# A change to a kernel

A Trainium2 kernel in raw Bass. Each change is traced through the code before it is run; then its result is given, and at the end why.

## The inputs

From the reference program:

~~~python
D_MODEL = 1024
BATCH = 1
SEQ = 1024
DEPTH = 2
DEC_BATCH = 8
DEC_SEQ = 1
PAST_LEN = 1024
PAGE_SIZE = 128
N_A_LAYERS = DEPTH // 2
N_B_LAYERS = DEPTH - N_A_LAYERS
D_RNN = D_MODEL
LRU_HEADS = 8
LRU_BLOCK = D_RNN // LRU_HEADS
LRU_CONV_W = 4
LRU_C = 8.0
N_HEADS = 16
HEAD_DIM = 64
N_KV_HEADS = 4
GROUP = N_HEADS // N_KV_HEADS
Q_WIDTH = N_HEADS * HEAD_DIM
L_CMP = 32
D_CMP = 16
CMP_HIDDEN = 128
L_SEL = 64
TOP_N = 8
WINDOW = 512
Q_BLOCK = 128
ROT_DIM = HEAD_DIM // 4
ROPE_THETA = 500000.0
N_KV_SLOTS = 4
D_FF = 3 * D_MODEL
FFN_CONV_W = 3
N_MOD = 6
EPS = 1e-6
NEG_INF = -1e30
FORCED_SCORE = 1e6
kernel_name = 'hawk_nsa_yoco_decode_step'
~~~

The reference program's inputs, by name, type and shape:

~~~text
x_prompt: float32 [1, 1024, 1024]
x_sample: float32 [8, 1, 1024]
c_prompt: float32 [1, 1024]
c_sample: float32 [8, 1024]
cache_nsa_kv: float32 [80, 128, 4, 4, 64]
page_table: int32 [8, 8]
state_nsa_win: float32 [8, 512, 2, 4, 64]
state_lru_h: float32 [1, 8, 1024]
state_lru_conv: float32 [1, 8, 3, 1024]
state_ffn_conv: float32 [2, 8, 2, 6144]
w_mod: float32 [2, 1024, 6144]
b_mod: float32 [2, 6144]
g_norm: float32 [2, 4, 1024]
w_lru_in: float32 [1, 1024, 2048]
b_lru_in: float32 [1, 2048]
w_lru_conv: float32 [1, 4, 1024]
b_lru_conv: float32 [1, 1024]
w_lru_gate: float32 [1, 2, 8, 128, 128]
b_lru_gate: float32 [1, 2, 1024]
lru_lambda: float32 [1, 1024]
w_lru_out: float32 [1, 1024, 1024]
g_kv: float32 [1024]
w_mod_kv: float32 [1024, 2048]
b_mod_kv: float32 [2048]
w_kv: float32 [1024, 1536]
pe_cmp: float32 [2, 32, 64]
w_cmp1: float32 [2, 2048, 128]
b_cmp1: float32 [2, 128]
w_cmp2: float32 [2, 128, 64]
w_nsa_qg: float32 [1, 1024, 1072]
w_nsa_out: float32 [1, 1024, 1024]
w_ffn_in: float32 [2, 1024, 6144]
w_ffn_conv: float32 [2, 3, 6144]
b_ffn_conv: float32 [2, 6144]
w_ffn_out: float32 [2, 3072, 1024]
~~~

## The kernel

This version passes the check below. Parts that the changes do not touch are left out, as marked.

~~~python
import numpy as np
import concourse.bass as bass
from concourse import mybir
F32 = mybir.dt.float32
F32R = mybir.dt.float32r
I32 = mybir.dt.int32
ALU = mybir.AluOpType
ACT = mybir.ActivationFunctionType
AXX = mybir.AxisListType.X
ds = bass.ds
P = 128
D = 1024
# ... lines 13 to 27 left out
QT = NPR // P
# ... lines 29 to 39 left out
for _n, _w in _names:
    VC[_n] = _at
# ... lines 42 to 44 left out
PLACE = {slot: n for n, slot in enumerate(SLOTS)}
# ... lines 46 to 54 left out
def after(eng, sem, count):
    if not (isinstance(count, int) and count <= 0):
        eng.wait_ge(sem, count)
# ... lines 58 to 64 left out
def build(nc, a, o):
    base = 16512
    at = [base]
    def sb(name, shape, dt=F32, offset=None):
        size = 4 * int(np.prod(shape[1:]))
        if offset is None:
# ... lines 71 to 94 left out
    mark, dmark, pmark = misc[0:1, 3:4], misc[0:1, 4:5], misc[0:1, 5:6]
# ... lines 96 to 131 left out
    def norm_bufs(region):
        return pack([(f"{n}_{region}", [P, TOK], F32) for n in ("sq0", "sq1", "t0", "t1", "h0", "h1")], region)
# ... lines 134 to 146 left out
    VT = [kvbuf("v_sel", [P, QT, 256], F32, 49152), kvbuf("v_win", [P, QT, 256], F32, 57344)]
# ... lines 148 to 156 left out
    selm = awbuf("selm", [P, 4, QT, 16])
    gtok = awbuf("gtok", [P, QT, 48])
# ... lines 159 to 165 left out
    RING = 32
    ring = [kvbuf(f"ring{h}", [P, RING * P], F32, 32768 * h) for h in range(2)]
    pbuf = [kvbuf(f"pbuf{i}", [P, NPR], F32, 4096 * i) for i in range(2)]
    C = pack([("w1k", [P, 16, P], F32), ("w1v", [P, 16, P], F32), ("w2", [P, 2, 64], F32), ("pe", [P, 64], F32),
              ("hid", [P, 2, 4, 64], F32), ("kc", [P, 2, 2, 64], F32), ("vc", [P, 2, P], F32),
              ("cadd", [P, QT, 64], F32), ("cmul", [P, QT, 64], F32), ("m1", [P, QT, 16], F32), ("m2", [P, QT, 16], F32),
# ... lines 172 to 175 left out
    OC = view("oc", 2, [P, KT, TOK])
# ... lines 177 to 187 left out
    def run_of(start, limit, items):
        off = start
        out = []
        for n, shape, dt in items:
            out.append(sb(n, shape, dt, offset=off))
# ... lines 193 to 208 left out
    PA = nc.alloc_psum_tensor("PA", [P, NCH, 512], F32).ap()
    PB = nc.alloc_psum_tensor("PB", [P, NCH, 512], F32).ap()
    PC = nc.alloc_psum_tensor("PC", [P, 512], F32).ap()
    PD = nc.alloc_psum_tensor("PD", [P, 512], F32).ap()
    PS = [PA, PB]
    S = {}
    def sem(n):
        if n not in S:
            S[n] = nc.alloc_semaphore(n)
        return S[n]
# ... lines 219 to 228 left out
    def rows_of(pe, landed, bank, cs=csil, tiles=mt, loaded="mt_in"):
        pe.wait_ge(sem(loaded), landed)
        for k in range(KT):
            q = 32 * (k % 4)
            mm = pe.matmul(bank[q:q + 32, 0:2 * P].rearrange("p (e n) -> p e n", n=P), cs[:, NC * k:NC * k + 32],
                           tiles[:, :, k * P:(k + 1) * P], start=(k < 4), stop=(k >= 4), skip_group_check=True)
# ... lines 235 to 250 left out
    def row_out(act, p, bank, rows=mr):
        act.wait_ge(sem("md_rows"), p + 1)
        after(act, sem("md_fold"), p)
        act.activation(rows, bank[:, 0:2 * P].rearrange("p (e n) -> p e n", n=P), ACT.Copy).then_inc(sem("md_ev"), 1)
    def add_bias(dve, d0, n, src, folded):
        t = d0 + FIRST
        dst = modT[:, t:t + n, :] if isinstance(d0, int) else modT[:, ds(t, n), :]
        bias = vec[:, t:t + n] if isinstance(d0, int) else vec[:, ds(t, n)]
        dve.wait_ge(sem("md_fold"), folded)
        dve.tensor_tensor(dst, src.rearrange("p (q c) -> p q c", c=NC), bias.unsqueeze(2).broadcast_to([P, n, NC]),
# ... lines 261 to 267 left out
    def mod_load(sp, p, tiles=mt):
        after(sp, sem("md_rows"), p)
        t = p * 2 + FIRST
        src = a["mw"][t:t + 2] if isinstance(p, int) else a["mw"][ds(t, 2)]
        sp.dma_start(tiles, src.rearrange("t p n -> p t n")).then_inc(sem("mt_in"), 16)
# ... lines 273 to 292 left out
    def sq_of(n, k):
        r = ACC[n]
        return NB[r][f"sq{k % 2}_{r}"] if k else NB[r][f"t0_{r}"]
# ... lines 296 to 305 left out
    def warm(pe, bank, products):
        for _ in range(products):
            pe.matmul(bank[:, 0:P], ident, ident, start=True, stop=True, skip_group_check=True)
    def stats(pe, n, evicted):
# ... lines 310 to 318 left out
        if n < 7:
            after(pe, sem("md_add"), 9 if n == 1 else 0)
# ... lines 321 to 334 left out
    def ffn_act(act, l):
        E0, D0, t0 = FFN_EV[l], FFN_DONE[l], (T_FFN0, T_FFN1)[l]
        act.wait_ge(sem("x_spill"), (64, 192)[l])
        def pair(c, p, mod):
            n = c * PAIRS + (p + FT * l)
            for b, u in enumerate(("ua", "ub")):
# ... lines 341 to 346 left out
                after(act, sem("conv_done"), n * 2 - (1 - b))
                act.activation(c3(F[u][:, 2:2 + WIDE]), PS[(D0 + b) % 2][:, :, 0:CW], ACT.Copy).then_inc(sem("ev_act"), 1)
# ... lines 349 to 352 left out
        def first_sums():
            for n in range(KT):
                act.wait_ge(sem("tile_done"), D0 + 10 + n + 1)
                act.activation(c3(O0[:, n, :]), PS[(D0 + n) % 2][:, :, 0:CH], ACT.Copy).then_inc(sem("sum_out"), 1)
# ... lines 357 to 365 left out
    def ffn_dve(dve, l):
# ... lines 367 to 386 left out
        def conv(c, p, n, f):
            for b, (u, z) in enumerate(((F["ua"], F["za"]), (F["ub"], F["zb"]))):
# ... lines 389 to 392 left out
                if last:
                    dve.wait_ge(sem("tile_done"), c * 16 + (D0 + 2 * p + b + 1))
                    ps = PS[(D0 + b) % 2]
# ... lines 396 to 445 left out
        def sums_out(c, first):
            for n in range(KT):
                dve.wait_ge(sem("tile_done"), c * 16 + (D0 + 10 + n + 1 if not (first == "last") else D0 + 8 + n + 1))
                ps = PS[(D0 + n) % 2][:, :, 0:CH]
                dst = c3(O0[:, n, :])
                dve.tensor_tensor(dst, dst, ps, ALU.add).then_inc(sem("sum_out"), 1)
# ... lines 452 to 481 left out
    def ffn_pe(pe, tile, norm_tiles, l):
        t0 = (T_FFN0, T_FFN1)[l]
        E0, V0, D0 = FFN_EV[l], 48 * l, FFN_DONE[l]
        def products(ws, ps, acts, k, w0, first, last):
            whi, wlo = w_hi[ws], w_lo[ws]
            for n, (w, x) in enumerate(((whi, acts[0]), (whi, acts[1]), (wlo, acts[0]))):
                for c in range(NCH):
                    mm = pe.matmul(PS[ps][:, c, 0:CH], w[:, w0:w0 + P], x[:, k, c * CH:(c + 1) * CH],
# ... lines 490 to 499 left out
        def down(c, w, last_chunk=False):
            if last_chunk:
# ... lines 502 to 509 left out
                for i in range(NCH):
# ... lines 511 to 514 left out
                    for b in range(2):
                        for wt, x in ((whi, G[0]), (whi, G[1]), (wlo, G[0])):
                            mm = pe.matmul(PS[(D0 + b) % 2][:, i, 0:CH], wt[:, 3 * 256 + b * P:3 * 256 + (b + 1) * P],
                                           x[:, 3, i * CH:(i + 1) * CH], start=False, stop=(wt is wlo))
# ... lines 519 to 559 left out
        use, at_use = {}, 0
# ... lines 561 to 567 left out
    def kv_act(act):
        def out(n):
            if n in ROT:
                act.wait_ge(sem("kb_rotated"), ROT.index(n) + 1)
# ... lines 572 to 574 left out
        for n in range(12):
# ... lines 576 to 583 left out
            act.activation(c3(kb[n % 2]), PS[n % 2][:, :, 0:CW], ACT.Copy).then_inc(sem("ev_act"), 1)
# ... lines 585 to 724 left out
    def norm_act(act, n, x_done, scale):
        r = NREG[n]
        root = NB[r][f"t0_{r}"][:, 0:256]
        for k in range(KT):
# ... lines 729 to 732 left out
            act.activation(NB[r][f"sq{k % 2}_{r}"][:, 0:NPR], X[:, k, 0:NPR], ACT.Square).then_inc(sem("sq_ready"), 1)
# ... lines 734 to 745 left out
    def gates_pe(pe):
        pe.wait_ge(sem("gate_tanh"), 1)
        for i in range(QT):
# ... lines 749 to 752 left out
    def q_act(act):
        act.wait_ge(sem("x_spill"), 128)
        for n in range(9):
            act.wait_ge(sem("tile_done"), Q_DONE + n + 1)
            after(act, sem("q_scaled"), n)
            act.activation(c3(q_rows(n)), PS[n % 2][:, :, 0:CW], ACT.Copy).then_inc(sem("ev_act"), 1)
# ... lines 759 to 762 left out
    def q_dve(dve):
# ... lines 764 to 777 left out
        dve.tensor_scalar(flat(gtok), PC[:, 0:QT * 48], 0.5, 0.5, ALU.mult, ALU.add)
# ... lines 779 to 793 left out
    def stage_c_pe(pe):
# ... lines 795 to 813 left out
        for half in range(2):
            pe.matmul(PA[64 * half:64 * half + 64, 0, 0:126], C["w2"][:, 0, :],
                      C["hid"][:, 0, half:4:2, 0:63], start=True, stop=True)
        for half in range(2):
# ... lines 818 to 822 left out
        def scores(u):
            t, i = u // QT, u % QT
# ... lines 825 to 833 left out
        for u in range(16):
            t = u // QT
# ... lines 836 to 855 left out
    def stage_c_act(act):
# ... lines 857 to 861 left out
        def exps(u):
            sc = blocks(pbuf[u % 2][:, 0:512], u % QT)
# ... lines 864 to 866 left out
        for u in range(16):
            t, i = u // QT, u % QT
# ... lines 869 to 871 left out
            after(act, sem("oc_mm"), u)
# ... lines 873 to 907 left out
    def stage_c_dve(dve):
        dve.wait_ge(sem("cmp_mm"), 4)
        for half in range(2):
# ... lines 911 to 919 left out
        def shifted(u):
            i = u % QT
# ... lines 922 to 926 left out
            dve.tensor_tensor(ps[:, :, edge], ps[:, :, edge], bc(C["cadd"][:, i, edge]), ALU.add)
            dve.drain()
            dve.tensor_reduce(C["cm"], ps, AXX, ALU.max)
            dve.drain()
            dve.tensor_tensor(s3, ps, bn(C["cm"], i), ALU.subtract).then_inc(sem("cs_ready"), 1)
            dve.drain()
            dve.memset(dmark, 0.0).then_inc(sem("sc_read"), 1)
        shifted(0)
        for u in range(16):
            t, i = u // QT, u % QT
            pb = pbuf[u % 2]
            s3 = blocks(pb[:, 0:512], i)
            if u + 1 < 16:
                shifted(u + 1)
            dve.wait_ge(sem("ce_ready"), u + 1)
            if i == 0:
                dve.tensor_tensor(s3, s3, bc(C["cmul"][:, i, 0:seen(i)]), ALU.mult)
                dve.drain()
            dve.tensor_reduce(C["cs"], s3, AXX, ALU.add)
            dve.drain()
            if i == 0:
                dve.tensor_scalar(C["cs"], C["cs"], 1e-30, None, ALU.max)
                dve.drain()
            dve.reciprocal(C["cs"], C["cs"])
            dve.drain()
            dve.tensor_tensor(s3, s3, bn(C["cs"], i), ALU.mult).then_inc(sem("pc_done"), 1)
            dve.drain()
            dve.tensor_reduce(C["im0"][:, :, 0:seen(i)],
                              pb[:, 0:512].rearrange("p (r h n) -> p h n r", r=4, h=2)[:, :, 0:seen(i), :], AXX, ALU.add)
            dve.drain()
            q4 = C["im0"].rearrange("p h (j q) -> p h j q", q=4)
            im = C["im"][:, :, i % 4, :]
            dve.tensor_reduce(im, q4, AXX, ALU.add)
            dve.drain()
            dve.tensor_tensor(im[:, :, 1:16], im[:, :, 1:16], q4[:, :, 0:15, 3], ALU.add)
            dve.drain()
            if i % 4 == 3:
                select_four(dve, t, i - 3)
            if 4 <= u <= 6:
                rotate_dve(dve, u - 4)
            if u >= 4 and u % 4 == 0:
                add_bias(dve, 56 + 2 * u, 8, PB[:, 2, 0:8 * NC], 32 + u)
                if u != 8:
                    prepare(dve, 7 + u // 4)
        add_bias(dve, 88, 8, PB[:, 2, 0:8 * NC], 48)
        prepare(dve, 11)
        dve.drain()
    def rotate_dve(dve, step):
        tables = [t.unsqueeze(1).broadcast_to([P, 2, TOK]) for t in (cosT, sinT)]
        if step == 0:
            dve.wait_ge(sem("qpk_in"), 16 * 4)
            dve.tensor_tensor(qpk, qpk, tables[0], ALU.mult)
        elif step == 1:
            dve.tensor_tensor(qsw, qsw, tables[1], ALU.mult)
        else:
            dve.tensor_tensor(qpk, qpk, qsw, ALU.add).then_inc(sem("q_turned"), 1)
        dve.drain()
    def pack_out(sp):
        sp.wait_ge(sem("q_scaled"), 8)
        for h in range(2):
            sp.dma_start(q_dram[0].rearrange("(n h d) c -> h d n c", h=2, d=16)[h], QR[64 * h:64 * h + 16]).then_inc(sem("qpk_out"), 16)
            for half in range(2):
                to = q_dram[1].rearrange("(n h a d) c -> h a d n c", h=2, a=2, d=8)[h][1 - half]
                sp.dma_start(to, QR[64 * h + 8 * half:64 * h + 8 * half + 8]).then_inc(sem("qpk_out"), 16)
    def tables_in(sp):
        sp.wait_ge(sem("kb_rotated"), 4)
        for dst, src in ((cosT, a["cos_packed"]), (sinT, a["sin_packed"])):
            sp.dma_start(dst, src).then_inc(sem("qpk_in"), 16)
    def pack_in(sp):
        sp.wait_ge(sem("cmp_mm"), 4)
        sp.wait_ge(sem("qpk_out"), 16 * 6)
        for i, dst in enumerate((qpk, qsw)):
            sp.dma_start(dst, q_dram[i].rearrange("(t p) c -> p t c", p=P)).then_inc(sem("qpk_in"), 16)
    def turned_out(act):
        act.wait_ge(sem("q_turned"), 1)
        act.dma_start(q_dram[2].rearrange("(t p) c -> p t c", p=P), qpk).then_inc(sem("qpk_turned"), 16)
    def turned_back(act, t):
        act.wait_ge(sem("qpk_turned"), 16)
        act.wait_ge(sem("sc_done"), 8 * (t + 1))
        act.wait_ge(sem("ts_kept"), 1)
# ... lines 1007 to 1049 stand in the diff
        pe.wait_ge(sem("oc_done"), 16)
# ... lines 1051 to 1072 stand in the diff
                        mm = pe.transpose(PCD[e][:, c:c + 64], ring[half][q, x * P:(x + 1) * P], ident[q, q])
# ... lines 1074 to 1088 stand in the diff
            mm.then_inc(sem("pv_done"), 1)
        for s in range(NG + LAG + 1):
            if 0 <= s - LAG < NG:
                transposes(s - LAG)
            if s < NG:
                scores(s)
# ... lines 1095 to 1101 stand in the diff
        def copy_out(g):
            act.wait_ge(sem("t0_done"), g + 1)
            after(act, sem("pv_done"), g - 1)
            to, of = half_rows(g, 0)
            act.activation(to, of, ACT.Copy).then_inc(sem("pt0_ready"), 1)
            if g % 2:
                act.wait_ge(sem("t1_done"), g + 1)
                to, of = half_rows(g, 1)
                act.activation(to, of, ACT.Copy).then_inc(sem("pt_odd_ready"), 1)
        def exps(u):
            n = len(branch_tiles(BLOCKS[u // 2][2], u % 2)) * P
            for half in range(2):
                act.wait_ge(sem("max_done"), 2 * UNIT_END[u] + half + 1)
                p = ring[half][:, SLOT[u] * P:SLOT[u] * P + n]
                act.activation(p, p, ACT.Exp, bias=nmx[:, u % 16, half:half + 1], scale=-1.0,
                               accum_out=psm[:, u % 16, half:half + 1]).then_inc(sem("exp_done"), 1)
        for s in range(NG + LAG):
            if 0 <= s - LAG:
                copy_out(s - LAG)
            for u in range(NU):
                if UNIT_END[u] == s - 1:
                    exps(u)
# ... lines 1124 to 1138 stand in the diff
                    if b == 0 and k < i:
                        v3 = lambda ap: ap.rearrange("p (j k) -> p j k", k=64)
                        m = selm[:, 2 * t + half, i, 2 * k:2 * (k + w)].unsqueeze(2).broadcast_to([P, 2 * w, 64])
                        mx = dve.tensor_tensor_reduce(v3(pb), v3(ps), m, -SCALE, first, ALU.add, ALU.min, nm)
                    else:
                        c0 = 640 - (i + 1 - k) * P
                        mx = dve.tensor_tensor_reduce(pb, ps, wmask[:, c0:c0 + w * P], -SCALE, first, ALU.add, ALU.min, nm)
                    dve.drain()
                mx.then_inc(sem("max_done"), 1)
        def copy_out(g):
            dve.wait_ge(sem("t1_done"), g + 1)
            after(dve, sem("pv_done"), g - 1)
            to, of = half_rows(g, 1)
            dve.tensor_copy(to, of).then_inc(sem("pt_even_ready"), 1)
        def add(j):
# ... lines 1154 to 1160 stand in the diff
                    dve.wait_ge(sem("exp_done"), 2 * (u + 1))
# ... lines 1162 to 1169 stand in the diff
    def stage_c_pool(pool):
        for u in range(16):
            t, i = u // QT, u % QT
            pb = pbuf[u % 2]
            pool.wait_ge(sem("pc_done"), u + 1)
            if u >= 2:
                pool.wait_ge(sem("ctr_done"), u - 1)
            if i < 2:
                pool.memset(pb[:, 512:1024], 0.0)
                pool.drain()
            pool.tensor_tensor(blocks(pb[:, 512:1024], i), blocks(pb[:, 0:512], i),
                               gtok[:, i, t * 8:t * 8 + 8].unsqueeze(2).broadcast_to([P, 8, seen(i)]), ALU.mult).then_inc(sem("pg_ready"), 1)
    def att_pool(pool):
        for u in range(NU):
            r, t, i = BLOCKS[u // 2]
            b = u % 2
            n = len(branch_tiles(i, b)) * P
            pool.wait_ge(sem("sum_inverted"), u + 1)
            pool.tensor_tensor(pmark, zero[0:1], zero[0:1], ALU.add)
            for half in range(2):
                gate = 16 + (2 * b + t) * 8 + 2 * r + half
                p = ring[half][:, SLOT[u] * P:SLOT[u] * P + n]
                pool.tensor_scalar(p, p, gtok[:, i, gate:gate + 1], psm[:, u % 16, half:half + 1],
                                   ALU.mult, ALU.mult).then_inc(sem("p_ready"), 1)
            pool.drain()
    SR = NS * 16
    PG = 768
    FILL = (PAGES + 1) * 16
    def new_rows(pe, s, b, out, rhs_of):
        q = s // 2
        for t in range(2):
            mm = pe.matmul(out, qpad[b][:, s, t, :], rhs_of(t), start=(s % 2 == 0 and t == 0), stop=(s % 2 == 1 and t == 1),
                           skip_group_check=True)
        return mm
    def smp_pe(pe):
        pe.wait_ge(sem("oc_added"), 64)
        pe.wait_ge(sem("smp_in"), 16 * 7)
        def rows(bank, c0, n, s):
            q = 32 * (s // 2)
            return bank[q:q + 32, c0:c0 + n]
        def key_rows():
            pe.wait_ge(sem("qpad_ready"), 2)
            for q in range(0, NS, 2):
                for b in range(2):
                    for s in (q, q + 1):
                        new_rows(pe, s, 1, rows(PA[:, 2, :], b, 1, s), lambda t: k_new[:, b, t, s:s + 1])
        for s in range(NS + 1):
            if s < NS:
                big = sbuf_s[s % 2]
                pe.wait_ge(sem(f"page_in{s % 2}"), FILL * (s // 2 + 1))
                if s:
                    pe.wait_ge(sem("shid_ready"), s)
                out = [PB[:, 1 + kv, 0:260].rearrange("p (g c) -> p g c", c=65) for kv in range(2)]
                for kv in range(2):
                    for m in range(16):
                        rhs = big[:, :, kv * 256 + (m % 8) * 32:kv * 256 + (m % 8) * 32 + 32].rearrange("p j (g b) -> p j g b", b=8)
                        dst = out[kv][:, :, 1:65] if m < 8 else out[kv][:, :, 0:64]
                        mm = pe.matmul(dst.rearrange("p g (j b) -> p j g b", b=8), (sw1k if kv == 0 else sw1v)[:, m, :],
                                       rhs, start=(m == 0), stop=(m == 15), skip_group_check=True)
                mm.then_inc(sem("shid_done"), 1)
            if s == 0:
                key_rows()
            if s >= 1:
                pe.wait_ge(sem("shid_ready"), s)
                if s >= 2:
                    pe.wait_ge(sem("skc_ready"), s - 1)
                for half in range(2):
                    pe.matmul(PC[64 * half:64 * half + 64, 0:126], sw2[:, 0, :], shid[:, 0, half:4:2, 0:63], start=True,
                              stop=True, skip_group_check=True)
                for g in range(4):
                    mm = pe.matmul(PD[0:63, g * 64:(g + 1) * 64], shid[:, 1, g, 0:63], sw2[:, 1, :], start=True, stop=True,
                                   skip_group_check=True)
                mm.then_inc(sem("skc_done"), 1)
            if s < NS:
                for c in range(2):
                    new_rows(pe, s, 1, rows(PA[:, c, :], 0, 512, s), lambda t: big[:, 4 * c:4 * c + 4, 512 + t * P:512 + (t + 1) * P])
                new_rows(pe, s, 1, rows(PB[:, 0, :], 0, 512, s), lambda t: skw[s % 2][:, t, :]).then_inc(sem("page_used"), 1)
            if s >= 1:
                pe.wait_ge(sem("skc_ready"), s)
                mm = new_rows(pe, s - 1, 0, rows(PA[:, 2, :], 64, 63, s - 1), lambda t: kcs[:, t, :])
# ... lines 1250 to 1287 left out
    def smp_act(act):
# ... lines 1289 to 1296 left out
        for n, (buf, w) in enumerate(((s_c, 63), (s_w, 513), (s_s, 1025))):
# ... lines 1298 to 1311 left out
    def smp_dve(dve):
# ... lines 1313 to 1315 left out
        for b, src in enumerate((ts, QR[:, :, NPR:TOK])):
# ... lines 1317 to 1379 left out
        dve.memset(dmark, 0.0).then_inc(sem("pT_ready"), 1)
# ... lines 1381 to 1384 left out
        for t in range(2):
            for half in range(2):
                hs = slice(64 * half, 64 * half + 64)
                for par in range(2):
                    x0 = 48 * par + 8 * t + 4 * half
                    dst = OC[hs, 4 * t:4 * t + 4, NPR + par:TOK:2].rearrange("p r (a s) -> p a s r", a=2)
                    cp = dve.tensor_copy(dst, rows4[hs, :, t, :, x0:x0 + 4])
# ... lines 1392 to 1397 left out
    def smp_sp(sp):
# ... lines 1399 to 1402 left out
        for dst, n in ((sw1k, "w1k"), (sw1v, "w1v"), (sw2, "w2"), (perm, "rowsum"), (sE, "rows"), (s_hm, "head_of_row"), (s_smp, "sample_of_row")):
            sp.dma_start(flat(dst), a[n]).then_inc(sem("smp_in"), 16)
        sp.wait_ge(sem("ptab_in"), 16)
        def pages(s, src, dst, name):
            for j in range(PAGES):
                page = sp.value_load(ptab[0:1, s * PAGES + j:s * PAGES + j + 1], min_val=0, max_val=NPHYS - 1)
                sp.dma_start(dst(j), a[src][ds(page, 1)].rearrange("o p n -> (o p) n")).then_inc(sem(name), 16)
        for s in range(NS):
            if s == 1:
                sp.wait_ge(sem("oc_added"), 64)
# ... lines 1413 to 1424 left out
    def _(sp):
        for dst, src in ((cT, a["cT"]), (vec, a["vec"]), (fold, a["fold"]), (ident, a["ident"])):
            sp.dma_start(dst, src).then_inc(sem("const_in"), 16)
# ... lines 1428 to 1432 left out
        def tile_load(t, b):
            after(sp, sem("w_split"), t - 1)
# ... lines 1435 to 1449 left out
        def gate_weights(j):
            after(sp, sem("gate_mm"), j * 3)
# ... lines 1452 to 1478 left out
        def ffn_loads(l, t0, x_done, h_done):
# ... lines 1480 to 1486 left out
            if l == 0:
# ... lines 1488 to 1491 left out
                def chunk(c):
                    for n in range(12):
                        tile_load((c - 1) * 12 + (t0 + 8 + n), n % 2)
                        if n in (1, 3, 9, 11):
                            mod_load(sp, c * PAIRS + (12 + (1, 3, 9, 11).index(n)))
# ... lines 1497 to 1509 left out
        for dst, src in ((cosT, a["cos"]), (sinT, a["sin"])):
            sp.dma_start(dst, src).then_inc(sem("rope_in"), 16)
# ... lines 1512 to 1520 left out
        for dst, n in ((C["cadd"], "cadd"), (C["cmul"], "cmul"), (C["m1"], "m1"), (C["m2"], "m2"), (wmask, "wmask")):
            sp.dma_start(flat(dst), a[n]).then_inc(sem("att_in"), 16)
# ... lines 1523 to 1554 left out
    def _(pool):
        def split(t, b, landed, done, into=None, raw=None):
            hi, lo = into or (w_hi[b], w_lo[b])
            raw = w_raw[b] if raw is None else raw
            pool.wait_ge(sem(f"w_in{b}"), landed)
            after(pool, sem("tile_done"), done)
# ... lines 1561 to 1572 left out
        def ffn_splits(t0, d0):
# ... lines 1574 to 1577 left out
            for i, d in enumerate((-1, 0, 2, 4)):
# ... lines 1579 to 1598 left out
    def _(act):
# ... lines 1600 to 1603 left out
        def squares(n, src, ready):
            b = NB[NREG[n]]
            for k in range(KT):
# ... lines 1607 to 1610 left out
                act.activation(b[f"sq{k % 2}_{NREG[n]}"], src[:, k, :], ACT.Square).then_inc(sem("sq_ready"), 1)
# ... lines 1612 to 1620 left out
        def modulate(n, dst, scale, shift):
            b = NB[NREG[n]]
            for k in range(KT):
                act.wait_ge(sem("t_ready"), k + 1)
                t, h = b[f"t{k % 2}_{NREG[n]}"], b[f"h{k % 2}_{NREG[n]}"]
                act.activation(dst[0][:, k, 0:NPR], t[:, 0:NPR], ACT.Identity, bias=mcol(shift, k), scale=mcol(scale, k))
# ... lines 1627 to 1636 left out
        def lru_gates(j):
            act.activation(mark, deps[0:1, :], ACT.Tanh)
            row_out(act, j, PD)
            for c in range(NCH):
                act.wait_ge(sem("gate_mm"), j * 3 + c + 1)
                act.activation(mark, deps[0:1, :], ACT.Copy)
                if c == 0:
                    after(act, sem("ti_used"), j)
# ... lines 1645 to 1651 left out
            after(act, sem("lq_used"), j)
# ... lines 1653 to 1656 left out
        def lru_root(j):
            after(act, sem("root_used"), j)
# ... lines 1659 to 1686 left out
        def lru_u(j):
# ... lines 1688 to 1693 left out
            after(act, sem("u_used"), j)
# ... lines 1695 to 1712 left out
        for n in range(KT):
            act.wait_ge(sem("tile_done"), 16 + n + 1)
            square(act, 1, n, PS[n % 2][:, :, 0:CH])
            act.activation(c3(O1[:, n, :]), PS[n % 2][:, :, 0:CH], ACT.Copy).then_inc(sem("ev_act"), 1)
# ... lines 1717 to 1733 left out
        for n in range(KT):
            act.wait_ge(sem("tile_done"), 141 + n + 1)
            square(act, 5, n, PS[(141 + n) % 2][:, :, 0:CH])
            act.activation(c3(O1[:, n, :]), PS[(141 + n) % 2][:, :, 0:CH], ACT.Copy).then_inc(sem("ev_act"), 1)
# ... lines 1738 to 1745 left out
    def _(pe):
        def sums(n):
            for k in range(KT):
                pe.wait_ge(sem("sq_ready"), 4 * n + k + 1)
                b = NB[NREG[n]][f"sq{k % 2}_{NREG[n]}"]
# ... lines 1751 to 1753 left out
        def tile(t, ws, ps, acts, K=KT, kw=P, off=0, h0=None, between=None, hs="h_ready", width=CH, freed=None):
            whi, wlo = (w_hi[ws], w_lo[ws]) if isinstance(ws, int) else ws
            for k in range(K):
                if h0 is not None:
                    pe.wait_ge(sem(hs), h0 + k + 1)
                w0 = k * kw + off
                for n, (w, x) in enumerate(((whi, acts[0]), (whi, acts[1]), (wlo, acts[0]))):
                    for c in range(NCH):
                        mm = pe.matmul(PS[ps][:, c, 0:width], w[:, w0:w0 + P], x[:, k, c * width:(c + 1) * width],
# ... lines 1763 to 1785 left out
        def norm_tiles(t, p0, hn, evicted, n):
            r = NREG[n]
            root = NB[r][f"t0_{r}"]
            for b in range(2):
                pe.wait_ge(sem("w_split"), t + b + 1)
                after(pe, sem("ev_act"), evicted + b)
            def terms(b, k, pairs, first, last):
                for i, (w, x) in enumerate(pairs):
                    for c in range(NCH):
                        mm = pe.matmul(PS[(p0 + b) % 2][:, c, 0:CW], w[(t + b) % 2][:, k * P:(k + 1) * P],
                                       x[:, k, c * CW:(c + 1) * CW], start=(first and i == 0), stop=last)
                return mm
            def row_sums(k):
                pe.wait_ge(sem("sq_ready"), 4 * n + k + 1)
                sq = NB[r][f"sq{k % 2}_{r}"]
# ... lines 1801 to 1828 left out
        def first_tiles(t, p0, hn, evicted):
            pe.wait_ge(sem("edge_hi"), hn)
            for part in range(2):
                if part:
                    pe.wait_ge(sem("edge_lo"), hn)
                for b in range(2):
                    if part == 0:
                        pe.wait_ge(sem("w_split"), t + b + 1)
                        after(pe, sem("ev_act"), evicted + b)
                    whi, wlo = w_hi[(t + b) % 2], w_lo[(t + b) % 2]
                    for k in range(KT):
                        if b == 0:
                            pe.wait_ge(sem("h_ready" if part else "hi_done"), 8 * hn + k + 1)
                        for n, (w, x) in enumerate(((whi, HB[1]),) if part else ((whi, HB[0]), (wlo, HB[0]))):
                            for c in range(NCH):
                                mm = pe.matmul(PS[(p0 + b) % 2][:, c, 0:CW], w[:, k * P:(k + 1) * P],
# ... lines 1845 to 1848 left out
        def lru_mod(j):
            after(pe, sem("gate_ev"), j * 3)
# ... lines 1851 to 1854 left out
        def gate_chunk(j, c):
# ... lines 1856 to 1859 left out
            after(pe, sem("gate_ev"), j * 3 + c)
# ... lines 1861 to 1865 left out
        def lru_pair(j):
            for b in range(2):
                pe.wait_ge(sem("w_split"), j * 2 + b + 1)
                after(pe, sem("ev_act"), j * 2 + b - 1)
# ... lines 1870 to 1879 left out
        def out_terms(n, k, thirds=range(NCH)):
            for i, (w, x) in enumerate(((w_hi[n], SS[0]), (w_hi[n], SS[1]), (w_lo[n], SS[0]))):
                for c in thirds:
                    mm = pe.matmul(PS[n][:, c, 0:CH], w[:, k * P:(k + 1) * P], x[:, k, c * CH:(c + 1) * CH],
# ... lines 1884 to 1916 left out
        def project(t0, p0, ev0, acts, n, ready):
            def pair(i):
                for b in range(2):
                    pe.wait_ge(sem("w_split"), i * 2 + t0 + b + 1)
                    after(pe, sem("ev_act"), i * 2 + ev0 + b - 1)
# ... lines 1922 to 1948 left out
    def _(dve):
# ... lines 1950 to 1991 left out
        def modulate(n, src, dst, scale, shift):
# ... lines 1993 to 1998 left out
            dve.memset(dmark, 0.0).then_inc(sem("prep_done"), 1)
# ... lines 2000 to 2004 left out
            dve.tensor_copy(dst[0][:, :, NPR:TOK], ts)
            dve.drain()
            dve.tensor_tensor(dst[1][:, :, NPR:TOK], ts, dst[0][:, :, NPR:TOK].bitcast(F32), ALU.subtract)
            for k in range(KT + 1):
                if k < KT:
                    if k >= 2:
                        dve.wait_ge(sem("hi_done"), k - 1)
                    dve.tensor_tensor(b[f"t{k % 2}_{NREG[n]}"][:, 0:NPR], src[:, k, 0:NPR], rms[:, 0:NPR],
                                      ALU.mult).then_inc(sem("t_ready"), 1)
                if k >= 1:
                    dve.wait_ge(sem("hi_done"), k)
                    dve.tensor_tensor(dst[1][:, k - 1, 0:NPR], b[f"h{(k - 1) % 2}_{NREG[n]}"][:, 0:NPR],
                                      dst[0][:, k - 1, 0:NPR].bitcast(F32), ALU.subtract).then_inc(sem("h_ready"), 1)
            dve.drain()
        def residual(r, n, src, gate, scale=None, shift=None):
# ... lines 2020 to 2034 left out
            def weighted(k):
                dve.tensor_tensor(b[f"t{k % 2}_{NREG[n]}"][:, 0:NPR], src[:, k, 0:NPR], rows, ALU.mult)
            def added(k):
                dve.scalar_tensor_tensor(X[:, k, 0:NPR], b[f"t{k % 2}_{NREG[n]}"][:, 0:NPR], mcol(gate, k),
# ... lines 2039 to 2042 left out
            if scale is not None:
# ... lines 2044 to 2053 left out
            if scale is not None:
# ... lines 2055 to 2198 left out
def _tile(w):
    return w.reshape(KT, P, -1).transpose(1, 0, 2).reshape(P, -1)
def _ffn_tiles(w_in, w_out):
    def up(f):
        return [_tile(w_in[:, f * P:(f + 1) * P]), _tile(w_in[:, DFF + f * P:DFF + (f + 1) * P])]
# ... lines 2204 to 2206 left out
    tiles = []
    for c in range(CHUNKS):
        tiles += up(PAIRS * c)
        if c:
            tiles += down(c - 1)
        for p in range(1, PAIRS):
            tiles += up(PAIRS * c + p)
    return tiles + down(CHUNKS - 1)
def _constants():
# ... lines 2216 to 2231 left out
    q = np.arange(P)[:, None, None] + P * np.arange(QT)[None, :, None]
# ... lines 2233 to 2246 left out
    s, t, half, r = row // 16, row % 16 // 8, row % 8 // 4, row % 4
# ... lines 2248 to 2252 left out
def _layout(I):
# ... lines 2254 to 2262 left out
    a["mw"] = np.stack([_tile(wm[:, n * D + j * P:n * D + (j + 1) * P]) for n in SLOTS for j in range(KT)])
# ... lines 2264 to 2271 left out
    tiles = []
    for j in range(KT):
        tiles += [_tile(w[:, j * P:(j + 1) * P]), _tile(w[:, D + j * P:D + (j + 1) * P])]
    tiles += [_tile(A("w_lru_out")[0][:, j * P:(j + 1) * P]) for j in range(KT)]
    tiles += _ffn_tiles(A("w_ffn_in")[0], A("w_ffn_out")[0])
    tiles += [_tile(A("w_kv")[:, n * P:(n + 1) * P]) for n in range(12)]
# ... lines 2278 to 2280 left out
    tiles += [_tile(w[:, q]) for q in heads]
    gates = [D + (8 * t + 4 * h + r) * 3 + b for b in range(3) for t in range(2) for r in range(4) for h in range(2)]
    tiles += [_tile(np.concatenate([w[:, gates], np.zeros((D, 80), np.float32)], 1))]
    w = A("w_nsa_out")[0][np.concatenate(heads)]
    tiles += [_tile(w[:, j * P:(j + 1) * P]) for j in range(KT)]
    tiles += _ffn_tiles(A("w_ffn_in")[1], A("w_ffn_out")[1])
    a["w"] = np.stack(tiles)
# ... lines 2288 to 2304 left out
def _arrange(g):
# ... lines 2306 to 2315 left out
    for l in range(2):
        t = g[f"ffn_tail{l}"].reshape(P, 48, 10).transpose(2, 1, 0).reshape(10, 2 * DFF)
        old = g[f"fst{l}"].reshape(P, 48, 2, NS).transpose(3, 2, 1, 0).reshape(NS, 2, 2 * DFF)
        fp.append(t[None, :2])
        fs.append(np.concatenate([old[:, 1:], t[2:, None]], 1))
# ... lines 2321 to 2337 left out
~~~

## The check

Each version is built for the chip and then run in the instruction-level simulator with its race detector on. The run must end, and the outputs must be finite and agree with the reference within bounds. A version can fail by a data race, a semaphore race, a deadlock, NaN or inf, wrong values, a read of memory that it has not written, or a refusal by the build. The simulator fills memory that was never written with NaN and refuses most reads of bytes that still belong to an earlier tile.

## Change 1, to the kernel above

~~~diff
--- before.py
+++ after.py
@@ -1007,43 +1007,39 @@
         for h in range(2):
             act.dma_start(QR[64 * h:64 * h + 16, 4 * t:4 * t + 4, :],
                           q_dram[2][t * P:(t + 1) * P].rearrange("(n h d) c -> h d n c", h=2, d=16)[h]).then_inc(sem("q_back"), 16)
-    BLOCKS = [(r, t, i) for r in range(4) for t in range(2) for i in range(QT)]
+    BLOCKS = [(r, t, i) for r in range(4) for t in range(2) for i in (7, 3, 6, 2, 5, 1, 4, 0)]
     LAG = 5
     def branch_tiles(i, b):
         return list(range(0 if b == 0 else max(0, i - 4), i + 1))
-    GROUPS, LAST_GROUP, FIRST_GROUP, UNIT_END, SLOT, EVICTED = [], [], [], [], [], []
-    _pos, _owner = 0, [None] * RING
+    TILES, UNIT_END, SLOT = [], [], []
+    _pos = 0
     for _j, (_r, _t, _i) in enumerate(BLOCKS):
-        _tiles = []
         for _b in range(2):
             _kt = branch_tiles(_i, _b)
             if _pos + len(_kt) > RING:
                 _pos = 0
             SLOT.append(_pos)
-            _tiles += [(_b, _k, _pos + _n) for _n, _k in enumerate(_kt)]
+            TILES += [(_j, _b, _k, _pos + _n) for _n, _k in enumerate(_kt)]
             _pos += len(_kt)
-            UNIT_END.append(None)
-        FIRST_GROUP.append(len(GROUPS))
-        for _p in range(0, len(_tiles), 4):
-            _g = _tiles[_p:_p + 4]
-            EVICTED.append(max([_owner[_x] + 1 for _, _, _x in _g if _owner[_x] is not None], default=0))
-            for _b, _k, _x in _g:
-                _owner[_x] = len(GROUPS)
-                UNIT_END[2 * _j + _b] = len(GROUPS)
-            GROUPS.append((_j, _g))
-        LAST_GROUP.append(len(GROUPS) - 1)
+            UNIT_END.append((len(TILES) - 1) // 4)
+    GROUPS = [TILES[_p:_p + 4] for _p in range(0, len(TILES), 4)]
     NG = len(GROUPS)
     NU = 2 * len(BLOCKS)
+    LAST_GROUP = [max(g for g in range(NG) if any(_tile[0] == _j for _tile in GROUPS[g])) for _j in range(len(BLOCKS))]
+    EVICTED, _owner = [], {}
+    for _g, _tiles in enumerate(GROUPS):
+        EVICTED.append(max([_owner[_x] + 1 for _, _, _, _x in _tiles if _x in _owner], default=0))
+        _owner.update((_x, _g) for _, _, _, _x in _tiles)
     def runs(g, split_diagonal):
-        j, tiles = GROUPS[g]
-        i = BLOCKS[j][2]
         out = []
-        for n, (b, k, x) in enumerate(tiles):
-            if out and out[-1][0] == b and not (split_diagonal and b == 0 and k == i):
-                out[-1][4] += 1
+        for n, (j, b, k, x) in enumerate(GROUPS[g]):
+            if out and out[-1][:2] == [j, b] and not (split_diagonal and b == 0 and k == BLOCKS[j][2]):
+                out[-1][5] += 1
             else:
-                out.append([b, k, x, n, 1])
+                out.append([j, b, k, x, n, 1])
         return out
+    def out_place(j):
+        return PS[j % 2][:, 2, j // 2 % 2 * P:j // 2 % 2 * P + P]
     def att_pe(pe):
         pe.wait_ge(sem("sc_read"), 16)
         pe.wait_ge(sem("ct_ready"), 16)
@@ -1051,22 +1047,22 @@
         pe.wait_ge(sem("md_add"), 18)
         pe.wait_ge(sem("q_back"), 16 * 4)
         def scores(g):
-            r, t, i = BLOCKS[GROUPS[g][0]]
             after(pe, sem("max_done"), 2 * (g - 1))
-            for b, k, x, n, w in runs(g, False):
+            for j, b, k, x, n, w in runs(g, False):
+                r, t, i = BLOCKS[j]
                 for half in range(2):
                     hs = slice(64 * half, 64 * half + 64)
                     mm = pe.matmul(PS[half][:, g % 2, n * P:(n + w) * P], QR[hs, r + 4 * t, i * P:(i + 1) * P],
                                    KH[b][hs, t, k * P:(k + w) * P], start=True, stop=True, skip_group_check=True)
             mm.then_inc(sem("s_done"), 1)
         def transposes(g):
-            j, tiles = GROUPS[g]
-            pe.wait_ge(sem("p_ready"), 2 * (2 * j + tiles[-1][0]) + 2)
+            tiles = GROUPS[g]
+            pe.wait_ge(sem("p_ready"), 2 * (2 * tiles[-1][0] + tiles[-1][1]) + 2)
             after(pe, sem("pt0_ready"), g)
             after(pe, sem("pt_even_ready"), (g + 1) // 2)
             after(pe, sem("pt_odd_ready"), g // 2)
             for half in range(2):
-                for n, (b, k, x) in enumerate(tiles):
+                for n, (j, b, k, x) in enumerate(tiles):
                     for e in range(2):
                         q = slice(64 * e, 64 * e + 64)
                         c = half * 256 + n * 64
@@ -1074,15 +1070,14 @@
                         if half == 1 and n == len(tiles) - 1:
                             mm.then_inc(sem(f"t{e}_done"), 1)
         def values(g):
-            j, tiles = GROUPS[g]
-            r, t, i = BLOCKS[j]
-            if g == FIRST_GROUP[j]:
-                after(pe, sem("oc_added"), j - 1)
+            tiles = GROUPS[g]
+            after(pe, sem("oc_added"), tiles[-1][0] - 3)
             pe.wait_ge(sem("pt0_ready"), g + 1)
             pe.wait_ge(sem("pt_odd_ready" if g % 2 else "pt_even_ready"), g // 2 + 1)
-            for n, (b, k, x) in enumerate(tiles):
+            for n, (j, b, k, x) in enumerate(tiles):
+                r, t, i = BLOCKS[j]
                 for half in range(2):
-                    mm = pe.matmul(PS[j % 2][64 * half:64 * half + 64, 2, 0:P],
+                    mm = pe.matmul(out_place(j)[64 * half:64 * half + 64, :],
                                    VT[b][:, k, t * P + 64 * half:t * P + 64 * half + 64],
                                    pt[g % 2][:, half, n * P:(n + 1) * P], start=(b == 0 and k == 0),
                                    stop=(b == 1 and k == i), skip_group_check=True)
@@ -1095,7 +1090,7 @@
             if 0 <= s - LAG - 1:
                 values(s - LAG - 1)
     def half_rows(g, e):
-        n = len(GROUPS[g][1])
+        n = len(GROUPS[g])
         to = pt[g % 2][:, :, 0:n * P].rearrange("p h (n q) -> p h n q", q=P)[:, :, :, 64 * e:64 * e + 64]
         return to, PCD[e].rearrange("p (h n q) -> p h n q", h=2, q=64)[:, :, 0:n, :]
     def att_act(act):
@@ -1124,15 +1119,13 @@
         act.drain()
     def att_dve(dve):
         def maxima(g):
-            j, tiles = GROUPS[g]
-            r, t, i = BLOCKS[j]
             dve.wait_ge(sem("s_done"), g + 1)
+            after(dve, sem("t0_done"), EVICTED[g])
+            after(dve, sem("t1_done"), EVICTED[g])
+            dve.memset(dmark, 0.0)
             for half in range(2):
-                if half == 0:
-                    after(dve, sem("t0_done"), EVICTED[g])
-                    after(dve, sem("t1_done"), EVICTED[g])
-                dve.memset(dmark, 0.0)
-                for b, k, x, n, w in runs(g, True):
+                for j, b, k, x, n, w in runs(g, True):
+                    r, t, i = BLOCKS[j]
                     ps, pb = PS[half][:, g % 2, n * P:(n + w) * P], ring[half][:, x * P:(x + w) * P]
                     nm = nmx[:, (2 * j + b) % 16, half:half + 1]
                     first = 3e38 if k == branch_tiles(i, b)[0] else nm
@@ -1154,7 +1147,7 @@
             r, t, i = BLOCKS[j]
             dve.wait_ge(sem("pv_done"), LAST_GROUP[j] + 1)
             dst = OC[:, r + 4 * t, i * P:(i + 1) * P]
-            dve.tensor_tensor(dst, dst, PS[j % 2][:, 2, 0:P], ALU.add).then_inc(sem("oc_added"), 1)
+            dve.tensor_tensor(dst, dst, out_place(j), ALU.add).then_inc(sem("oc_added"), 1)
         for s in range(NG + LAG + 2):
             for u in range(NU):
                 if UNIT_END[u] == s - 2:
@@ -1162,8 +1155,9 @@
                     dve.reciprocal(psm[:, u % 16, :], psm[:, u % 16, :]).then_inc(sem("sum_inverted"), 1)
             if 0 <= s - LAG < NG and (s - LAG) % 2 == 0:
                 copy_out(s - LAG)
-            if s - LAG - 2 in LAST_GROUP:
-                add(LAST_GROUP.index(s - LAG - 2))
+            for j in range(len(BLOCKS)):
+                if LAST_GROUP[j] == s - LAG - 2:
+                    add(j)
             if s < NG:
                 maxima(s)
         dve.drain()
~~~

### Trace

1. The diff, hunk by hunk.
   - Hunk 1: `BLOCKS` takes the order (7, 3, 6, 2, 5, 1, 4, 0). Groups of four are cut from one flat `TILES` list, so a group may span blocks. `UNIT_END`, `LAST_GROUP`, `EVICTED` and `runs` are rebuilt. The new `out_place(j)` names bank 2 of `PS[j % 2]`, columns 0:128 or 128:256 by `j // 2 % 2`.
   - Hunk 2 (`att_pe`): `scores` and `transposes` unpack `j` per tile. The `p_ready` count uses the last tile's unit.
   - Hunk 3 (`values`): the wait becomes `after(pe, sem("oc_added"), tiles[-1][0] - 3)` on every group. The output moves to `out_place(j)`.
   - Hunk 4: `half_rows` uses `len(GROUPS[g])`.
   - Hunk 5 (`maxima`): eviction waits and the `dmark` memset come once per group, before both halves.
   - Hunks 6 and 7: `add` reads `out_place(j)`, and the loop finds every `j` whose last group is s-7.

2. Shapes of the lists. A block holds (i+1) + min(i+1, 5) tiles: 13, 8, 12, 6, 11, 4, 10, 2 in the new order, 66 per (r, t). Eight rounds give 528 tiles, so NG = 132 with no short group. Tile ranges in the first round are block 0: 0-12, block 1: 13-20, block 2: 21-32, block 3: 33-38, block 4: 39-49, block 5: 50-53, block 6: 54-63, block 7: 64-65. Block 8 starts at tile 66, in group 16. No index leaves its buffer: `half_rows` sees n = 4, and slots stay below 32 because of `if _pos + len(_kt) > RING`.

3. Does a run mix tiles that are not adjacent? `out[-1][:2] == [j, b]` breaks at each unit, and within a unit k and x both rise by one. The diagonal of branch 0 is still split off for the masks. That closes it.

4. Can a ring slot be overwritten early? A slot comes round after one whole lap, at least 25 tiles because a wrap wastes at most 7. That is at least six groups. `after(dve, sem("t0_done"), EVICTED[g])` and its t1 twin name the previous owner plus one, and both now stand ahead of the memset and both halves. Ordered.

5. Does a unit spanning groups deadlock? A unit of at most 8 tiles that begins at the end of group g ends by g+2. `transposes(g)` runs in PE step g+5. Its `p_ready` needs `exps` in ACT step g+3 and the reciprocal in DVE step g+4. ACT's `copy_out(g-2)` in that step needs `transposes(g-2)` at PE step g+3, and DVE's `copy_out(g-1)` needs PE step g+4. Scores for g+2 were issued at PE step g+2. For eviction, the owner e is at most s-6, so `transposes(e)` at PE step e+5 precedes any need for `maxima(s)`. No cycle there.

6. Does the new `oc_added` wait deadlock? In group 16 the last tile belongs to block 8, so the count is 5, meaning blocks 0 to 4 added. Block 4 ends at tile 49, group 12, so its add sits in DVE step 19, before anything that needs `values(16)` at PE step 22. At the tail, `LAST_GROUP` = 131 is added at s = 138, the last trip of `range(NG + LAG + 2)`. It ends.

7. Are the accumulator columns reused safely? Block j shares columns with j-4. The wait `tiles[-1][0] - 3` makes blocks through j-4 added. The bytes are safe.

8. Does `start=(b == 0 and k == 0)` of block j harm block j-2 in the same bank? The Trainium skill, "PSUM — Partial Sum Buffer", says a first matmul clears the written bits over the whole bank and its quadrants, not the data. Tiles run in block order, so j-2 has issued all its matmuls by then and only its data is read. The sums survive.

9. Now the bank itself. Blocks j and j-2 use the same `PS[j % 2][:, 2, ...]`: one 2 KiB bank, all 128 partitions, different columns. Can the matmuls of j write while `add(j - 2)` reads? The same skill page says that a TensorE write and a VectorE read of one bank and quadrant collide even at disjoint columns, and must be guarded by bank. The old code waited for `oc_added` at j-1 on the first group, so its single place per bank was guarded. The new count leaves j-2 and j-3 possibly not added.

10. Look for any other ordering. `values(g)` is at PE step g+6. Before it, `scores(g+6)` waits for `max_done` of 2(g+5), so `maxima(g+4)` has finished and with it adds in DVE steps up to g+4, that is last groups up to g-3. For even g, `copy_out(g)` at DVE step g+5 stands before that step's add, so it proves no more. For odd g the odd copy is ACT's. The `p_ready` chain of `transposes(g+1)` can prove more only if its unit ends late.

11. First trip: block 0 ends in group 3 (tile 12), so `add(0)` is in DVE step 10. Block 2 begins at tile 21, group 5, PE step 11. `scores(11)` needs `maxima(9)`. `transposes(6)` needs the unit of tile 27, ending in group 6, whose reciprocal is in DVE step 8; its `pt_even_ready` count 3 covers copies 0, 2, 4, the last in DVE step 9. The `oc_added` count is 2-3 = -1, which `after` skips. Nothing orders `add(0)`, reading PA bank 2 columns 0:128, before block 2's matmuls into PA bank 2 columns 128:256. In the other direction `add(0)` waits only for `pv_done` of 4, from group 3.

12. Middle trip: block 6 ends in group 15, `add(6)` is at DVE step 22 after `pv_done` 16, and block 8 writes PA bank 2 in group 16 right after. The two are triggered almost together: `add(6)` is released by group 15's last matmul, and PE goes on to group 16, which needs only `oc_added` 5. Overlap is likely here, not just possible. At the end of each round the 4, 0, 7 sequence repeats it.

13. Remaining places. Columns 128:256 of bank 2 are opened with a starting matmul, so no stale value is read. The reads of `out_place(j)` take one PSUM input beside an SBUF `dst`, which is legal. Several adds sharing one last group are handled by the loop.

14. Weighing: ring, semaphore counts and accumulation all hold. The fault is the unguarded PE write against the VectorE read in bank 2 of PA and PB, present from block 2 on. Values would be right if banks did not matter, so the remaining doubt is whether the detector judges by bank or by bytes. The expected result is a PSUM bank conflict reported as a data race.

Verdict before the run: it fails with a data race (chance of passing: 27 in 100).

### Result

The version failed with a data race.

~~~text
PsumBankConflict: PSUM bank conflict (core 0): PE WRITE(PA) and the earlier DVE READ(PA) both use PSUM bank 2, partitions 0-31, and nothing orders them: the earlier instruction is DVE instruction #1440 and engine PE is only synchronized with DVE instructions through #1437.
Prior Instruction I-29466 : DVE TensorTensor wait:S[pv_done]>=4 out=[dt.float32@oc_187_set+896:[[8256, 128], [1, 128]]] in=[dt.float32@oc_187_set+896:[[8256, 128], [1, 128]], dt.float32@PA_set+1024:[[1536, 128], [1, 128]]] op=AluOpType.add  update:S[oc_added]++1
Current Instruction I-16045 :  PE Matmult out=[dt.float32@PA_set+1152:[[1536, 64], [1, 128]]] in=[dt.float32@pt1_155_set+128:[[1024, 128], [1, 128]], dt.float32@v_sel_144_set:[[2048, 128], [1, 64]]] start_tensor_calc=True stop_tensor_calc=False tile_size=(128, 64) tile_position=(0, 0) 
~~~

## Trying a fix

Steps 9 and 11 found it: DVE #1440, released by `pv_done` >= 4, is `add(0)` reading bank 2 of PA at +1024, and the PE write at +1152 is block 2's `start`. `tiles[-1][0] - 3` omits j-2; the repair must count it by bank.

~~~diff
--- before.py
+++ after.py
@@ -1072,5 +1072,5 @@
         def values(g):
             tiles = GROUPS[g]
-            after(pe, sem("oc_added"), tiles[-1][0] - 3)
+            after(pe, sem("oc_added"), tiles[-1][0] - 1)
             pe.wait_ge(sem("pt0_ready"), g + 1)
             pe.wait_ge(sem("pt_odd_ready" if g % 2 else "pt_even_ready"), g // 2 + 1)
~~~

A count of j-1 puts `add(j - 2)` before block j writes its bank, in PA and PB alike. The risk is deadlock through groups that span blocks. No group holds three blocks, since the two-tile block starts at an even group offset, so `add(j - 2)` waits only for an earlier group's values. In DVE step s its predecessors need PE step s only through the transposes, which precede `values`. A second fault hidden so far remains possible. Chance of passing: 84 in 100.

The patched version passed the check.

The run confirms that the patched version builds, ends and passes with the race detector on, so the longer wait brings no deadlock in this check; it was not run on a chip. The patch cures the fault and keeps the new block order, the spanning groups and the two column places. It gives up the overlap of block j's matmuls with `add(j - 2)`, so the column split no longer buys one. The printed lines show no other place to mend.

## Why change 1 failed

The rule that decides the case is on the Trainium skill's page "PSUM — Partial Sum Buffer": guard by bank and quadrant, not by bytes. Before the change, `after(pe, sem("oc_added"), j - 1)` on a block's first group supplied that guard. A chip could be harmed too: where the accesses overlap in time, the page measures `PSUM_COLLISION` and mostly wrong reads, even at disjoint columns.

The trace in hindsight. The verdict of the trace was right. Steps 9 to 11 decided it, and step 11 names the reported pair.

Step 12 overreaches three times. "needs only `oc_added` 5" is false: `values(16)` also waits for `pt0_ready` 17 and `pt_even_ready` 9, though neither covers `add(6)`. "At the end of each round" is false: the eighth round has no next block, which leaves seven boundaries. "Right after" and "almost together" are too strong: between `values(15)` and block 8's first matmul PE issues `transposes(17)`, `scores(22)` and block 7's two tiles. The overlap that it calls likely was not measured.

Step 10 leaves a way open that the code closes, and misses the tail. The unit of the last tile in group g+1 ends by group g+3, so its reciprocal stands in DVE step g+5 at the latest, before that step's add: the `p_ready` chain never proves more than `scores(g+6)` does. And `scores(g+6)` exists only up to g = 125. Neither point touches the pair of step 11.

Step 14's "present from block 2 on" does not cover every block: block 3 starts in group 8, and `scores(14)` needs `max_done` 26, which already orders `add(1)` of DVE step 12.

The first result settles step 14's doubt: between two engines in PSUM the detector judges by bank and partitions, not by bytes. The patched version passed, so no second fault was hidden behind this one in the check.

To carry over. When a change moves a double-buffered matmul accumulator to other columns of the same PSUM bank and relaxes the wait on its reader, count the wait per bank and quadrant: the earlier block's VectorE read must finish before TensorE writes there.
